# Deeper software pipeline for the two attention branches: scores run two steps ahead of the value products, with new slot counts, fill shares and DMA scratch size

A Trainium2 kernel in Tile, reviewed for correctness before it was run.

## The reference

~~~python
import jax, jax.numpy as jnp
from jax import lax
import numpy as np
D_MODEL = 1024
BATCH = 1
SEQ = 1024
DEPTH = 1
PLE_DIM = 256
HEAD_DIM = 64
FOX_HEADS = 8
SB_HEADS = 8
FOX_WIDTH = FOX_HEADS * HEAD_DIM
SB_WIDTH = SB_HEADS * HEAD_DIM
D_FF = 2816
Q_BLOCK = 128
EPS = 1e-6
FORGET_BIAS_INIT = 2.0
IN_SIZES = (FOX_WIDTH, FOX_WIDTH, FOX_WIDTH, FOX_HEADS, SB_WIDTH, SB_WIDTH, SB_WIDTH, D_MODEL, D_MODEL)
IN_WIDTH = 3 * FOX_WIDTH + FOX_HEADS + 3 * SB_WIDTH + 2 * D_MODEL
kernel_name = "hybrid_fox_stickbreak_macaron_ple"
def rms_norm(x, g):
    xf = x.astype(jnp.float32)
    y = xf * lax.rsqrt(jnp.mean(xf * xf, axis=-1, keepdims=True) + EPS)
    return (y * g.astype(jnp.float32)).astype(x.dtype)
def swiglu(h, w_gate, w_up, w_down):
    return (jax.nn.silu(h @ w_gate) * (h @ w_up)) @ w_down
def to_blocks(t):
    b, s = t.shape[0], t.shape[1]
    return jnp.moveaxis(t.reshape(b, s // Q_BLOCK, Q_BLOCK, *t.shape[2:]), 1, 0)
def from_blocks(t):
    nb, b = t.shape[0], t.shape[1]
    return jnp.moveaxis(t, 0, 1).reshape(b, nb * Q_BLOCK, -1)
def forgetting_attention(q, k, v, log_f):
    s_len = q.shape[1]
    scale = HEAD_DIM ** -0.5
    F = jnp.cumsum(log_f, axis=1)
    Fk = jnp.transpose(F, (0, 2, 1))[:, :, None, :]
    kpos = jnp.arange(s_len)
    qpos = kpos.reshape(s_len // Q_BLOCK, Q_BLOCK)
    def one_block(args):
        qi, Fi, pi = args
        logits = jnp.einsum('bqhd,bkhd->bhqk', qi, k).astype(jnp.float32) * scale
        logits = logits + jnp.transpose(Fi, (0, 2, 1))[..., None] - Fk
        mask = pi[:, None] >= kpos[None, :]
        logits = jnp.where(mask, logits, -jnp.inf)
        w = jax.nn.softmax(logits, axis=-1)
        return jnp.einsum('bhqk,bkhd->bqhd', w.astype(v.dtype), v)
    out = lax.map(one_block, (to_blocks(q), to_blocks(F), qpos))
    return from_blocks(out)
def stick_breaking_attention(q, k, v):
    s_len = q.shape[1]
    scale = HEAD_DIM ** -0.5
    kpos = jnp.arange(s_len)
    qpos = kpos.reshape(s_len // Q_BLOCK, Q_BLOCK)
    def one_block(args):
        qi, pi = args
        z = jnp.einsum('bqhd,bkhd->bhqk', qi, k).astype(jnp.float32) * scale
        mask = kpos[None, :] < pi[:, None]
        log_beta = jax.nn.log_sigmoid(z)
        log_1m = jnp.where(mask, jax.nn.log_sigmoid(-z), 0.0)
        after = lax.cumsum(log_1m, axis=3, reverse=True) - log_1m
        a = jnp.where(mask, jnp.exp(log_beta + after), 0.0)
        return jnp.einsum('bhqk,bkhd->bqhd', a.astype(v.dtype), v)
    out = lax.map(one_block, (to_blocks(q), qpos))
    return from_blocks(out)
def split_columns(t):
    outs, start = [], 0
    for size in IN_SIZES:
        outs.append(t[..., start:start + size])
        start += size
    return outs
def setup_inputs(seed: int = 0) -> dict:
    key = jax.random.key(seed)
    ks = jax.random.split(key, 24)
    def w(k, shape, fan_in):
        return jax.random.normal(k, shape, jnp.float32) * (fan_in ** -0.5)
    def gain(k, shape):
        return 1.0 + 0.05 * jax.random.normal(k, shape, jnp.float32)
    L = DEPTH
    return {
        "x": jax.random.normal(ks[0], (BATCH, SEQ, D_MODEL), jnp.float32),
        "p": jax.random.normal(ks[1], (DEPTH, BATCH, SEQ, PLE_DIM), jnp.float32),
        "ffn1_norm": gain(ks[2], (L, D_MODEL)),
        "ffn1_w_gate": w(ks[3], (L, D_MODEL, D_FF), D_MODEL),
        "ffn1_w_up": w(ks[4], (L, D_MODEL, D_FF), D_MODEL),
        "ffn1_w_down": w(ks[5], (L, D_FF, D_MODEL), D_FF),
        "mix_norm": gain(ks[6], (L, D_MODEL)),
        "w_in": w(ks[7], (L, D_MODEL, IN_WIDTH), D_MODEL),
        "forget_bias": FORGET_BIAS_INIT + 0.1 * jax.random.normal(ks[8], (L, FOX_HEADS), jnp.float32),
        "q_norm": gain(ks[9], (L, HEAD_DIM)),
        "k_norm": gain(ks[10], (L, HEAD_DIM)),
        "w_branch_fox": w(ks[11], (L, FOX_WIDTH, D_MODEL), FOX_WIDTH),
        "w_branch_sb": w(ks[12], (L, SB_WIDTH, D_MODEL), SB_WIDTH),
        "w_out": w(ks[13], (L, D_MODEL, D_MODEL), D_MODEL),
        "ffn2_norm": gain(ks[14], (L, D_MODEL)),
        "ffn2_w_gate": w(ks[15], (L, D_MODEL, D_FF), D_MODEL),
        "ffn2_w_up": w(ks[16], (L, D_MODEL, D_FF), D_MODEL),
        "ffn2_w_down": w(ks[17], (L, D_FF, D_MODEL), D_FF),
        "ple_norm": gain(ks[18], (L, D_MODEL)),
        "w_ple_gate": w(ks[19], (L, D_MODEL, D_MODEL), D_MODEL),
        "w_ple_proj": w(ks[20], (L, PLE_DIM, D_MODEL), PLE_DIM),
    }
def reference(x, p, ffn1_norm, ffn1_w_gate, ffn1_w_up, ffn1_w_down, mix_norm, w_in,
              forget_bias, q_norm, k_norm, w_branch_fox, w_branch_sb, w_out,
              ffn2_norm, ffn2_w_gate, ffn2_w_up, ffn2_w_down, ple_norm,
              w_ple_gate, w_ple_proj):
    b, s_len, _ = x.shape
    for i in range(DEPTH):
        x = x + 0.5 * swiglu(rms_norm(x, ffn1_norm[i]), ffn1_w_gate[i], ffn1_w_up[i], ffn1_w_down[i])
        h = rms_norm(x, mix_norm[i])
        fq, fk, fv, f_logit, sq, sk, sv, g_fox, g_sb = split_columns(h @ w_in[i])
        fq = rms_norm(fq.reshape(b, s_len, FOX_HEADS, HEAD_DIM), q_norm[i])
        fk = rms_norm(fk.reshape(b, s_len, FOX_HEADS, HEAD_DIM), k_norm[i])
        fv = fv.reshape(b, s_len, FOX_HEADS, HEAD_DIM)
        log_f = jax.nn.log_sigmoid((f_logit + forget_bias[i]).astype(jnp.float32))
        y_fox = forgetting_attention(fq, fk, fv, log_f)
        sq = sq.reshape(b, s_len, SB_HEADS, HEAD_DIM)
        sk = sk.reshape(b, s_len, SB_HEADS, HEAD_DIM)
        sv = sv.reshape(b, s_len, SB_HEADS, HEAD_DIM)
        y_sb = stick_breaking_attention(sq, sk, sv)
        merged = (jax.nn.sigmoid(g_fox) * (y_fox @ w_branch_fox[i])
                  + jax.nn.sigmoid(g_sb) * (y_sb @ w_branch_sb[i]))
        x = x + merged @ w_out[i]
        x = x + 0.5 * swiglu(rms_norm(x, ffn2_norm[i]), ffn2_w_gate[i], ffn2_w_up[i], ffn2_w_down[i])
        x = x + jax.nn.sigmoid(rms_norm(x, ple_norm[i]) @ w_ple_gate[i]) * (p[i] @ w_ple_proj[i])
    return x
_drawn_inputs = setup_inputs
def setup_inputs(seed=0):
    import zlib
    import numpy as np
    out = dict(_drawn_inputs(seed))
    spreads = {}
    factors = {'ffn1_norm': 2.688,
     'forget_bias': 33.536,
     'q_norm': 7.221,
     'k_norm': 7.121,
     'ffn2_norm': 3.37,
     'ple_norm': 56.208}
    for name, (base, spread) in spreads.items():
        noise = np.random.default_rng([zlib.crc32(name.encode()), seed]).standard_normal(out[name].shape)
        drawn = base * np.exp(spread * noise) if base else spread * noise
        out[name] = __import__('jax').numpy.asarray(drawn.astype(out[name].dtype))
    for name, factor in factors.items():
        out[name] = (out[name] * factor).astype(out[name].dtype)
    return out
~~~

## The kernel before

This version passed the check below.

Parts that the change does not touch are left out, as marked.

~~~python
from contextlib import ExitStack
from itertools import chain as seq, islice
import types
import concourse.bass as bass
import concourse.tile as tile
from concourse import mybir
from concourse._compat import with_exitstack
from concourse.masks import make_identity
F32 = mybir.dt.float32
F32R = mybir.dt.float32r
BF16 = mybir.dt.bfloat16
AF = mybir.ActivationFunctionType
ALU = mybir.AluOpType
AX = mybir.AxisListType
NOSYNC = mybir.DependencyInfo(mybir.DependencyClass.NoSync, mybir.DependencyReason.DATA)
P = 128
S = 1024
D = 1024
FF = 2816
KD = D // P
NT = S // P
NF = FF // 256
HD = 64
NH = 8
EPS = 1e-6
BIG = 1e30
PSUM = {"sc": 3, "pt": 2, "av": 1, "pf": 2}
BUFS = {"X": 2, "H": 4, "RAW": 2, "WH": 3, "WL": 3, "T": 4, "GF": 2, "RN": 2,
        "Q": 2, "KH": 2, "KL": 2, "Y": 2, "PT": 5}
FQ, FK, FV, FL, SQ, SK, SV, GFOX, GSB = 0, 512, 1024, 1536, 1544, 2056, 2568, 3080, 4104
@with_exitstack
def tile_hybrid_decoder_layer(
    ctx: ExitStack,
    tc: tile.TileContext,
    x, p, ffn1_norm, ffn1_w_gate, ffn1_w_up, ffn1_w_down, mix_norm, w_in, forget_bias,
    q_norm, k_norm, w_branch_fox, w_branch_sb, w_out, ffn2_norm, ffn2_w_gate, ffn2_w_up,
    ffn2_w_down, ple_norm, w_ple_gate, w_ple_proj, out,
):
    nc = tc.nc
    cp = ctx.enter_context(tc.tile_pool(name="const", bufs=1))
    st = ctx.enter_context(tc.tile_pool(name="stats", bufs=4))
    sb = ctx.enter_context(tc.tile_pool(name="sb", bufs=2))
    pp = ctx.enter_context(tc.tile_pool(name="pp", bufs=2, space=bass.MemoryType.PSUM))
    dp = ctx.enter_context(tc.tile_pool(name="dram", bufs=1, space=bass.MemoryType.DRAM))
    uid = [0]
    def nm(s):
        uid[0] += 1
        return f"{s}_{uid[0]}"
    def slot(tag, shape, dt=F32):
        pad = -shape[-1] % 16
        t = sb.tile([*shape[:-1], shape[-1] + pad], dt, tag=tag, bufs=BUFS[tag], name=nm(tag))
        return t[:, :, :shape[-1]] if pad else t
    def stat(shape, tag, bufs=4):
        return st.tile(shape, F32, tag=tag, bufs=bufs, name=nm(tag))
    ring = [0, 0, 0]
    def bank(tag):
        return pp.tile([P, 512], F32, tag=tag, bufs=PSUM[tag], name=nm("ps"))
# ... lines 58 to 63 left out
    last = {}
    manual = [False]
    def pe(ins):
        order("pe", ins)
    def order(key, ins):
        prev = last.get(key)
        if prev is not None and not manual[0]:
            tc.add_manual_dep(ins.ins, prev.ins.name, NOSYNC, reason="order")
        last[key] = ins
    def f(ap):
        return ap.bitcast(F32)
    def run(steps):
        for _ in steps:
            pass
    def weave(steps, side):
        done = 0
        for _ in steps:
            done += 1
            for call in side.pop(done, ()):
                call()
        assert not side
    def split(hi, lo, src, eng_hi, eng_lo, ordered=False):
        a = nc.scalar.copy(hi, src) if eng_hi is nc.scalar else eng_hi.tensor_copy(hi, src)
        b = eng_lo.tensor_sub(lo, src, f(hi))
        if ordered:
            order("act" if eng_hi is nc.scalar else "dve", a)
            order("dve", b)
    def wload(pieces, nk, n, tags=("WH", "WL"), eng_lo=nc.gpsimd):
        return wsplit(wraw_load(pieces, nk, n), nk, n, tags, eng_lo)
    def wraw_load(pieces, nk, n, tag="RAW"):
        raw = slot(tag, [P, nk, n])
        c = 0
# ... lines 96 to 99 left out
        return raw
    def wsplit(raw, nk, n, tags=("WH", "WL"), eng_lo=nc.gpsimd):
        hi = whigh(raw, nk, n, tags[0])
        return hi, wlow(raw, hi, nk, n, tags[1], eng_lo)
# ... lines 104 to 107 left out
    def wlow(raw, hi, nk, n, tag, eng_lo=nc.gpsimd):
# ... lines 109 to 111 left out
        else:
            parts = [(slice(None), slice(i * nk // 2, (i + 1) * nk // 2)) for i in range(2)]
        for part in parts:
            ins = eng_lo.tensor_sub(lo[part], raw[part], f(hi[part]))
            if eng_lo is nc.gpsimd:
                order("wl", ins)
        return lo
    def kp(w):
        return w.rearrange("(k p) n -> p k n", p=P)
    identf = cp.tile([P, P], F32, name="identf")
    make_identity(nc, identf[:])
    mask_fox = cp.tile([P, P], F32, name="mask_fox")
    nc.gpsimd.memset(mask_fox[:], 0.0)
    nc.gpsimd.affine_select(mask_fox[:], mask_fox[:], [[-1, P]], ALU.is_ge, -BIG, base=0, channel_multiplier=1)
    mask_sb = cp.tile([P, P], F32, name="mask_sb")
    nc.gpsimd.memset(mask_sb[:], 0.0)
    nc.gpsimd.affine_select(mask_sb[:], mask_sb[:], [[-1, P]], ALU.is_ge, 1.0, base=-1, channel_multiplier=1)
    mhalf = cp.tile([P, 16], F32, name="mhalf")
    nc.vector.memset(mhalf[:], -0.5)
    xd = dp.tile([S, D], F32, name="x_mid")
    pd = dp.tile([S, D], F32, name="p_proj")
    yd = dp.tile([8, P, S], F32, name="y_pairs")
    gd = dp.tile([16, P, S], F32, name="gates")
    fd = dp.tile([NH, S], F32, name="forget_sums")
    ad = [dp.tile([NF, P, 7, 512], F32, name=f"hidden_{i}") for i in range(2)]
    def norm_begin(X, gain, first=None):
        if first is None:
            gB = slot("PT", [P, D])
            nc.sync.dma_start(gB[:], gain.partition_broadcast(P))
        else:
            gB = first["g"]
        return {"x": X, "g": gB, "hi": slot("H", [P, KD, 512], F32R), "lo": slot("H", [P, KD, 512], F32R), "h": {}, "r": {}}
    def combo_begin(X, gain, first=None, row=False):
        if first is None:
            gB = slot("PT", [P, D])
# ... lines 147 to 161 left out
    def busy(n):
# ... lines 163 to 167 left out
        for _ in range(n):
            pe(nc.tensor.matmul(ps[:], zero[0][:, 0:P], zero[0][:], start=True, stop=True))
    def norm_pre(N, t, tag="PT"):
        norm_stat(N, t, tag)
        norm_mul(N, t)
    def norm_stat(N, t, tag, first=False):
        xt = N["x"][:, t, :]
        h = N["h"][t] = slot(tag, [P, D])
# ... lines 176 to 217 left out
    def finished(X, dst, half, t):
        row = half * 512 + t * P
        nc.sync.dma_start(dst[row:row + P, :], X[half][:, t, :])
    def products(F, rest=()):
        F.load(2)
        for i in range(2):
# ... lines 224 to 291 left out
    HOMES = {"12": "X", 3: ("T",) * 4, 5: "H", 6: "H", 7: "X", 4: "X"}
    UP_TAGS = {"raw": {0: ("RAW", "RAW"), 1: ("WH", "WH"), 2: ("RAW", "RAW"), 3: ("WH", "WH"), 4: ("KH", "KL")}, "sum": {1: "WH", 2: "KL", 3: "KL"}, "w": ("Q", "Q", "KH", "KH"), "hl": ("WL", "WL", "WL", "KL") + ("PT",) * 4 + ("WL", "WL", "WL", "PT"), "B": HOMES}
    PR = ((0, 0, (0, 0)), (1, 1, (0, 0)), (4, 2, (0, 1)), (3, 3, (1, 1)), (6, 4, (0, 1)), (5, 5, (1, 1)), (2, 6, (1, 0)))
# ... lines 295 to 303 left out
    def make_down(wdown, hid, chunks, scale, sum_tags):
        D_ = {}
        OP = {}
        A_ = {}
# ... lines 308 to 393 left out
    def make_up(N, src, nm_, tags, first_fn, first_done=None, over=None):
        B = {}
# ... lines 396 to 400 left out
        def load(n):
            W[n] = {"r": [slot(t, [P, 4, 256]) for t in tags["raw"].get(n, (("WH", "WH"), ("KH", "KL"))[n % 2])]}
            for kh in range(2):
                nc.sync.dma_start(W[n]["r"][kh][:], src(n)[:, 4 * kh:4 * kh + 4, :])
        def part(n, m):
            r = W[n]["r"]
            one, two = slice(0, P), slice(P, 256)
# ... lines 408 to 487 left out
        C = {"w": {}, "t1": {}}
# ... lines 489 to 552 left out
    def ffn(N, wg, wu, wd, resid, hid, tags, entry, tail):
        wsrc = [kp(w[0]) for w in (wg, wu)]
        wdown = wd[0].rearrange("(j k p) n -> k p j n", k=2, p=P)
        LA = 4
        nm_ = 2 * NF
        seqn = up_order(nm_)
        U = make_up(N, lambda n: wsrc[n % 2][:, :, n // 2 * 256:n // 2 * 256 + 256], nm_, tags, AF.Silu)
        E = U.E
# ... lines 561 to 599 left out
        with tc.manual_schedule():
# ... lines 601 to 621 left out
            X = [slot("X", [P, 4, D]) for _ in range(2)]
# ... lines 623 to 654 left out
        manual[0] = False
    def wload_nat(w, cols, tags=(("WH", "WL"), ("WH", "WL")), eng_lo=nc.gpsimd):
        n = sum(b - a for a, b in cols)
        return [wload([kp(w)[:, 4 * kh:4 * kh + 4, a:b] for a, b in cols], 4, n, tags[kh], eng_lo) for kh in range(2)]
    ALT = (("T", "GF"), ("T", "RN"))
    win = w_in[0]
    hT = []
    lfs = cp.tile([P, NT, NH], F32, name="log_f")
    NAT = (("WH", "WL"), ("WH", "WL"))
# ... lines 664 to 710 left out
    def fox_qk_units(pair, cell, tags=NAT, sq_tag="PT", new_bank=fill_bank):
        add_load(cell, lambda: mix_nat([(FQ + pair * P, FQ + pair * P + P), (FK + pair * P, FK + pair * P + P)], tags))
        def unit(t):
# ... lines 714 to 720 left out
            N = cell["n"][half]
# ... lines 722 to 735 left out
    def fill_stacks(stacks, ps, cs, gain=None):
        Q, KH, KL = stacks
# ... lines 738 to 746 left out
    def fox_stack_units(cell, hh, out_cell, new_bank=fill_bank, pause=1.5):
        def unit(half):
# ... lines 749 to 751 left out
            N = cell["n"][half]
            ps = new_bank()
            for q in range(4):
                pe(nc.tensor.transpose(ps[:, q * P:(q + 1) * P], N[:, q, hh].rearrange("p s d -> p (s d)"), identf[:]))
                yield 0.109
            fill_stacks(out_cell["st"], ps, cs, gqk)
            yield pause
        return [(0.436 + pause, unit(0)), (0.436 + pause, unit(1))]
    def sb_stack_units(head, out_cell):
        c0 = head * HD
        add_load(out_cell, lambda: wload([kp(win)[:, :, SQ + c0:SQ + c0 + HD], kp(win)[:, :, SK + c0:SK + c0 + HD]], KD, P))
        def unit(half):
            weights(out_cell)
            if half == 0:
                out_cell["st"] = new_stacks()
            ps = bank("pf")
            yield from feat_steps(ps, half, out_cell["w"])
            fill_stacks(out_cell["st"], ps, slice(half * 512, half * 512 + 512))
        return [(24 * 0.216, unit(0)), (24 * 0.216, unit(1))]
    def g_units(m, new_bank=fill_bank):
        cell = {}
        add_load(cell, lambda: wload([kp(win)[:, :, GFOX + m * P:GFOX + m * P + P]], KD, P))
        def unit(half):
            ps = new_bank()
            yield from feat_steps(ps, half, weights(cell))
            g = slot("PT", [P, 512])
            order("act", nc.scalar.activation(g[:], ps[:], AF.Sigmoid))
            nc.sync.dma_start(gd[m, :, half * 512:half * 512 + 512], g[:])
        return [(24 * 0.216, unit(0)), (24 * 0.216, unit(1))]
    def p_units(d, pT, new_bank):
        cell = {}
        add_load(cell, lambda: wload([kp(w_ple_proj[0])[:, :, d * 512:d * 512 + 512]], 2, 512))
        def fetch():
            weights(cell, 1)
            for k in range(2):
                pT[k] = slot("RAW", [P, S])
                nc.sync.dma_start(pT[k][:], p[0, 0, k * P:(k + 1) * P, :])
            return
            yield
        def operand(k):
            if k == 0:
                pT["t"] = slot("X", [P, 2, 2, S], F32R)
            split(pT["t"][:, k, 0, :], pT["t"][:, k, 1, :], pT[k][:], nc.scalar, nc.vector)
            return
            yield
        def unit(t):
            w = weights(cell)
            ps = new_bank()
            n = 0
            for a, b in ((0, 0), (1, 0), (0, 1)):
                for k in range(2):
                    pe(nc.tensor.matmul(ps[:], pT["t"][:, k, a, t * P:(t + 1) * P], w[b][:, k, :], start=(n == 0), stop=(n == 5)))
                    n += 1
                    yield 0.216
            if t % 2 == 0:
                cell["o"] = slot("PT", [P, 2, 512])
            o = cell["o"]
            nc.scalar.copy(o[:, t % 2, :], ps[:])
# ... lines 810 to 813 left out
    def forget_logs(wk):
# ... lines 815 to 831 left out
        nc.vector.scalar_tensor_tensor(y, y, 0.0, acc, ALU.min, ALU.subtract)
        run = wk[:, 5, :].rearrange("p (a b) -> p a b", a=NT)
        nc.vector.tensor_copy(run[:, 0, :], lfs[:, 0, :])
        for i in range(1, NT):
            nc.vector.tensor_add(run[:, i, :], run[:, i - 1, :], lfs[:, i, :])
        return run
    def forget_sums(run):
        to = slot("GF", [P, 2, P])
        tri, ones = to[:, 0, :], to[:, 1, :]
        nc.gpsimd.memset(ones, 1.0)
        nc.gpsimd.affine_select(tri, ones, [[1, P]], ALU.is_ge, 0.0, base=0, channel_multiplier=-1)
        ps = [bank("sc"), bank("sc")]
        for i in range(NT):
            o = ps[i // 4][0:NH, (i % 4) * P:(i % 4 + 1) * P]
            if i:
                pe(nc.tensor.matmul(o, run[:, i - 1, :], ones, start=True, stop=False))
            pe(nc.tensor.matmul(o, lfs[:, i, :], tri, start=(i == 0), stop=True))
        fs = slot("PT", [NH, 2, 512])
        for i in range(2):
            nc.scalar.activation(fs[:, i, :], ps[i][0:NH, :], AF.Copy, scale=-1.0)
        nc.sync.dma_start(fd[:], fs[:].rearrange("p a b -> p (a b)"))
    def seg(n):
        return (1, n) if n <= 512 else (2, n // 2)
    def scan(*args):
        order("dve", nc.vector.tensor_tensor_scan(*args))
    def pop(upto=None):
        while pend and (upto is None or pend[0][:2] <= upto):
            pend.pop(0)[2]()
            if upto is None:
                break
    pend = []
    def scores(step, fill):
        step["pr"] = []
        Q, KH, KL = step["st"]["st"]
        fox = step["fox"]
        for i in (2 * step["c"], 2 * step["c"] + 1):
            n = (i + 1) * P
            na, w = seg(n)
            d0 = n - P
            T = slot("T", [P, S])
            if fox:
                m = stat([P, 3], "m")
                l = stat([P, 1], "l")
                fb = step["fb"]["t"]
                nc.gpsimd.tensor_add(T[:, d0:n], fb[:, d0:n], mask_fox[:])
                nm_ = 0
            else:
                G = slot(("GF", "RN")[i % 2], [P, S])
            for a in range(na):
                c0, c1 = a * w, (a + 1) * w
                ps = bank("sc")
                q = Q[:, i * P:(i + 1) * P]
                pe(nc.tensor.matmul(ps[:, :w], q, KH[:, c0:c1], start=True, stop=False))
                pe(nc.tensor.matmul(ps[:, :w], q, KL[:, c0:c1], start=False, stop=True))
                if fox:
                    for x0, x1, add in ((c0, min(c1, d0), fb), (max(c0, d0), c1, T)):
                        if x0 < x1:
                            nc.vector.tensor_tensor_reduce(T[:, x0:x1], add[:, x0:x1], ps[:, x0 - c0:x1 - c0], -1.0, m[:, nm_ - 1:nm_] if nm_ else 3e38, ALU.add, ALU.min, m[:, nm_:nm_ + 1])
                            nm_ += 1
                else:
                    nc.scalar.activation(G[:, c0:c1], ps[:, :w], AF.Sigmoid, scale=-(HD ** -0.5))
                    nc.scalar.activation(T[:, c0:c1], ps[:, :w], AF.Sigmoid, scale=HD ** -0.5)
            if fox:
                nc.scalar.activation(T[:, :n], T[:, :n], AF.Exp, bias=m[:, nm_ - 1:nm_], scale=-1.0, accum_out=l[:])
                nc.vector.reciprocal(l[:], l[:])
                nc.gpsimd.tensor_mul(T[:, :n], T[:, :n], l[:].broadcast_to([P, n]))
            else:
                nc.gpsimd.affine_select(T[:, d0:n], T[:, d0:n], [[-1, P]], ALU.is_ge, 0.0, base=-1, channel_multiplier=1)
                def part(kp, T=T, G=G, n=n, d0=d0):
                    c0 = kp * 256
                    c1 = min(c0 + 256, n)
                    z0 = max(c0, 1)
                    if c1 == n:
                        z1 = max(d0, 1)
                        g = G[:, z1:n][:, ::-1]
                        scan(g, g, mask_sb[:, z1 - d0:P][:, ::-1], 1.0, ALU.mult, ALU.max)
                        if z0 < d0:
                            g = G[:, z0:d0][:, ::-1]
                            scan(g, g, g, G[:, d0:d0 + 1], ALU.mult, ALU.bypass)
                        c1 = n - 1
                    else:
                        g = G[:, z0:c1][:, ::-1]
                        scan(g, g, g, G[:, c1:c1 + 1], ALU.mult, ALU.bypass)
                    nc.gpsimd.tensor_mul(T[:, c0:c1], T[:, c0:c1], G[:, c0 + 1:c1 + 1])
                part(step["c"])
                pend.extend((step["id"], -kp, lambda kp=kp, part=part: part(kp)) for kp in range(step["c"] - 1, -1, -1))
                pend.sort(key=lambda e: e[:2])
                pop()
            step["pr"].append(T)
            fill()
    def apply(step, fill):
        c = step["c"]
        v2 = step["v"]["v"]
        hd = step["head"] % 4
        av = bank("av")
        pts = {}
        def transposes(kpair):
            width = 512 if kpair < c else 384
            ps = bank("pt")
            for kb in (2 * kpair, 2 * kpair + 1):
                for j in range(2):
                    if kb == 2 * c + 1 and j == 0:
                        continue
                    col = (kb % 2) * 256 + (j * P if kb < 2 * c + 1 else 0)
                    pe(nc.tensor.transpose(ps[:, col:col + P], step["pr"][j][:, kb * P:(kb + 1) * P], identf[:]))
            pt = slot("PT", [P, 2, 512], F32R)
            high = nc.scalar.copy(pt[:, 0, :width], ps[:, :width])
            low = nc.vector.tensor_sub(pt[:, 1, :width], ps[:, :width], f(pt[:, 0, :width]))
            if not step["fox"]:
                order("dve", low)
                order("act", high)
            pts[kpair] = pt
        def values(kpair):
            pt = pts[kpair]
            mm = []
            for kb in (2 * kpair, 2 * kpair + 1):
                for b in range(2):
                    c0 = (kb % 2) * 256
                    if kb < 2 * c + 1:
                        mm.append((av[:, 0:256], v2[:, kb, hd, :], pt[:, b, c0:c0 + 256]))
                    else:
                        mm.append((av[:, P:256], v2[:, kb, hd, :], pt[:, b, c0:c0 + P]))
            if kpair == c:
                mm = [mm[0], mm[2], mm[3], mm[1]]
            for i, (o, lh, r) in enumerate(mm):
                pe(nc.tensor.matmul(o, lh, r, start=(kpair == c and i == 0), stop=(kpair == 0 and i == 3)))
        def turn_and_scan(kpair):
            transposes(kpair)
            pop()
            pop((step["id"], 2 - kpair))
            fill()
        pop((step["id"], 1 - c))
        turn_and_scan(c)
        for kpair in range(c - 1, -1, -1):
            turn_and_scan(kpair)
            if kpair + 2 <= c:
                values(kpair + 2)
        if c:
            values(1)
        fill()
        values(0)
        Y = step["y"]
        hh = step["head"] % 2
        ys = Y["t"][hh * HD:(hh + 1) * HD, c * 256:(c + 1) * 256]
        nc.scalar.copy(ys, av[HD:P, :256])
        nc.vector.tensor_add(ys, av[0:HD, :256], ys)
        if hh == 1 and c == 3 and step["last"] is False:
            nc.sync.dma_start(yd[Y["idx"]], Y["t"][:])
    FOX_PAIRS = [2, 3, 0, 1]
    mx = {}
    NG = 6
    def mix_start():
        mx["v"], mx["qk"] = {}, {}
        mx["u1"] = v_units(FV + 256, NH, mx["v"], wide_bank)
        tags = (("T", "Y"), ("T", "Y"))
        mx["u2"] = fox_qk_units(FOX_PAIRS[0], mx["qk"], tags, "KH", wide_bank)
        q0 = FOX_PAIRS[0] * P
        pieces = [[kp(win)[:, 4 * kh:4 * kh + 4, a:a + n] for a, n in cols] for cols in (((FV + 256, 256 + NH),), ((FQ + q0, P), (FK + q0, P))) for kh in range(2)]
        raws = {}
        N, Xs = [], []
        def gate_out(n, i, e):
            nc.sync.dma_start(gd[2 * n + i].rearrange("p (h n) -> p h n", h=2), e[:])
        def load_qk(i):
            if i == 0:
                raws["qk"] = [wraw_load(pieces[2 + kh], 4, 256, ("KH", "KL")[kh]) for kh in range(2)]
        cycle = ("WL", "WL", "WL", "Q", "Q", "PT")
        hl = ["WL", "WL", "WL", "KL"] + ["PT"] * 4 + ["WL", "WL", "WL", "PT"]
        hl += [cycle[k % 6] for k in range(12, 7 * NG - 6)] + ["WL", "WH", "WH", "Q"]
        tags_g = {"raw": UP_TAGS["raw"], "sum": UP_TAGS["sum"], "w": UP_TAGS["w"], "hl": hl, "t1": "X",
                  "B": {"12": "H", 3: "H", 5: ("Y", "Y", "PT", "PT"), 6: ("T",) * 4, 7: "X", 4: "X"}}
        F = make_up(N, lambda n: kp(win)[:, :, GFOX + n * 256:GFOX + n * 256 + 256], NG, tags_g, AF.Sigmoid, gate_out, load_qk)
        E = F.E
        def evict(n, m, ps):
            if m == 1:
                E[n] = [slot(t, [P, 2, 512]) for t in ("GF", "RN")]
            e1, e2 = E[n]
            if m == 1:
# ... lines 1009 to 1025 left out
        def begin(i, X):
            if not Xs:
                Xs.extend(X)
            up_begin(N, X, mix_norm[0], F, i)
        def end():
            up_first(N, F)
            seqn = up_order(NG)
            L = len(seqn)
            for s, (n, m) in enumerate(seqn):
# ... lines 1035 to 1038 left out
                if s == L - 16:
                    raws["v"] = [wraw_load(pieces[kh], 4, 256 + NH, "PT") for kh in range(2)]
                elif s == L - 5:
                    mx["v"]["w"] = [wsplit(raws["v"][kh], 4, 256 + NH, ("T", "WL")) for kh in range(2)]
                elif s == L - 2:
                    mx["qk"]["w"] = [wsplit(raws["qk"][kh], 4, 256, tags[kh]) for kh in range(2)]
            for cell in loads[:2]:
                cell[1] = None
            B0, B1 = N[0]["B"], (F.B["12"], F.B[3])
            hT.extend([lambda a, k: B0[k // 4][:, a, k % 4, :], lambda a, k: B1[k // 4][:, a, k % 4, :]])
            for _, g in mx["u1"]:
                run(g)
        return types.SimpleNamespace(begin=begin, step=lambda i, t: up_step(N, Xs, xd, F, i, t), end=end)
    def attention():
        fox_pairs = FOX_PAIRS
# ... lines 1054 to 1060 left out
        def run_all(units):
            for _, g in units:
                run(g)
        def mix(u, v):
            k = len(v) // len(u)
            r = []
            for i, a in enumerate(u):
                r.append(a)
                r += v[i * k:(i + 1) * k if i < len(u) - 1 else len(v)]
            return r
        u1, u2 = mx["u1"], mx["u2"]
# ... lines 1072 to 1076 left out
        p0, p1 = p_units(0, pT, any_bank), p_units(1, pT, any_bank)
        wk = slot("KL", [P, 6, NT * NH])
        sums = forget_logs(wk)
        run_all(p0[:1] + u2)
# ... lines 1081 to 1089 left out
        s14, g15, s15 = sst(14), g_units(15), sst(15)
        fox_branch = fox_branch_units()
        f = [fst(h) for h in range(1, 8)]
        fill = [mix(f[0], qk1[:7]),
                qk1[7:] + vx[:1] + f[1][:1] + vx[1:4] + f[1][1:],
                mix(f[2], vx[4:] + uq2[:3]),
                uq2[3:] + g12[:1] + f[3][:1] + g12[1:] + f[3][1:],
                mix(f[4], uq3[:6]),
                uq3[6:] + vy[:1] + f[5][:1] + vy[1:4] + f[5][1:],
                mix(f[6], vy[4:] + g13[:1]),
                g13[1:] + s8,
                s9 + vz[:2],
                vz[2:5] + s10,
                vz[5:] + s11,
                s12 + g14[:1],
                g14[1:] + s13,
                s14 + g15[:1],
                g15[1:] + s15,
                fox_branch[:7]]
        fbs = [{} for _ in range(8)]
        def load_fb(h):
            if h < 8:
                head = fox_pairs[h // 2] * 2 + h % 2
                fbs[h]["t"] = slot("GF", [P, S])
                nc.sync.dma_start(fbs[h]["t"][:], fd[head].partition_broadcast(P))
        load_fb(0)
        ys = {}
        prev = None
        for h in range(16):
            fox = h < 8
            if h % 2 == 0:
                idx = fox_pairs[h // 2] if fox else 4 + (h - 8) // 2
                ys[h // 2] = {"t": slot("Y", [P, S]), "idx": idx}
            head = ys[h // 2]["idx"] % 4 * 2 + h % 2
            v = (vf1, vf0, vs0, vs1)[h // 4]
            load_fb(h + 1)
            total = sum(u[0] for u in fill[h])
            state = [0.0, 0.0, 0]
            share = (7 / 22, 4 / 22, 5 / 22, 6 / 22) if fox else (0.22, 0.2, 0.3, 0.28)
            gens = [u[1] for u in fill[h]]
            def take(last=False):
                state[0] += total * share[state[2]] / (7, 4, 5, 6)[state[2]]
                while gens and (last or state[1] < state[0]):
                    cost = next(gens[0], None)
                    if cost is None:
                        gens.pop(0)
                    else:
                        state[1] += cost
            for c in range(4):
                y0, y1 = Y_AT.get((h, c), ((), ()))
                split_y(*y0)
                load_y(*y1)
                step = {"fox": fox, "c": c, "head": head, "st": stacks[h], "v": v, "y": ys[h // 2], "last": h == 15, "id": 4 * h + c}
                if fox:
                    step["fb"] = fbs[h]
                state[2] = c
                scores(step, take)
                if prev is not None:
                    apply(prev, take)
                prev = step
            take(True)
        rest = seq(*[g for _, g in fox_branch[7:]])
        apply(prev, lambda: run(islice(rest, 6)))
        run(rest)
        yt = ys[7]["t"]
        for half in range(2):
            cs = slice(half * 512, half * 512 + 512)
            split(yT[1][0][:, 3, cs], yT[1][1][:, 3, cs], yt[:, cs], nc.scalar, nc.vector)
    yT = []
    A = []
    Y_AT = {(14, 0): ((), range(4)), (14, 3): ((0, 1), (4, 5)), (15, 0): ((2, 3), (6,)), (15, 1): ((4, 5, 6), ())}
    Y_ = {}
    def load_y(*ks):
        for k in ks:
            if k == 0:
                Y_["t"] = slot("X", [P, 4, S])
            nc.sync.dma_start(Y_["t"][:, k % 4, :], yd[k])
    def split_y(*ks):
        for k in ks:
            g, i = divmod(k, 4)
            if i == 0:
                yT.append((slot("H", [P, 4, S], F32R), slot("H", [P, 4, S], F32R)))
            hi, lo = yT[g]
            split(hi[:, i, :], lo[:, i, :], Y_["t"][:, i, :], nc.scalar, nc.vector, True)
    def branch_steps(ps, g, m, half, w):
        i = 0
        for k in range(4):
            for a, b in ((0, 0), (0, 1), (1, 0)):
                pe(nc.tensor.matmul(ps[:], w[a][:, k, :], yT[g][b][:, k, half * 512:half * 512 + 512], start=(i == 0), stop=(i == 11)))
                i += 1
                yield 0.216
    def gated(dst, ps, gate, m, half):
        nc.sync.dma_start(dst, gd[gate * KD + m, :, half * 512:half * 512 + 512])
        nc.vector.tensor_mul(dst, dst, ps[:])
    def fox_branch_units():
        cells = [{} for _ in range(5)]
        for m in range(5):
            add_load(cells[m], lambda m=m: wload([kp(w_branch_fox[0])[:, :, m * P:(m + 1) * P]], 4, P))
        def unit(m, half):
            if half == 0:
                A.append(slot(("Q", "KH", "KL", "Y", "GF")[m], [P, S]))
            a = A[m]
            ps = bank("pf")
            yield from branch_steps(ps, 0, m, half, weights(cells[m]))
            gated(a[:, half * 512:half * 512 + 512], ps, 0, m, half)
        return [(12 * 0.216, unit(m, half)) for m in range(5) for half in range(2)]
    X = [slot("X", [P, 4, D]) for _ in range(2)]
    N = []
    def first_entry(F):
# ... lines 1199 to 1201 left out
        nc.scalar.activation(stat([P, 1], "ss")[:], mhalf[:, 0:1], AF.Silu)
        N.append(combo_begin(X[0], ffn1_norm[0], row=True))
        N.append(combo_begin(X[1], None, N[0]))
        busy(0)
        spread(N[0]["g"])
# ... lines 1207 to 1212 left out
        for t in range(4):
            norm_stat(N[0], t, ("PT", "WL", "WL", "PT")[t], True)
            norm_mul(N[0], t)
        busy(4)
# ... lines 1217 to 1229 left out
        norm_mul(N[1], 0)
        norm_stat(N[1], 2, "PT")
        norm_mul(N[1], 1)
        F.prep(0, 5)
        norm_stat(N[1], 3, "PT")
        F.prep(0, 4)
        F.plain(0, 0, (1,), False)
        norm_mul(N[1], 2)
        F.a(0)
# ... lines 1239 to 1242 left out
        products(F, (2, 3))
    tags = {"raw": {1: ("KH", "KL")}, "sum": {}, "w": ("Q", "Q", "KH", "KL"), "hl": ("WL", "WL", "WL", "WH") + ("PT",) * 4 + ("WL", "WL", "WL", "PT"), "B": HOMES}
    ffn(N, ffn1_w_gate, ffn1_w_up, ffn1_w_down, x[0], ad[0], tags, first_entry, mix_start())
    gqk = cp.tile([P, 1], F32, name="gqk")
# ... lines 1247 to 1250 left out
    od = dp.tile([4, P, 7, 512], F32, name="branch_sums")
    xm = dp.tile([S, D], F32, name="x_mix")
    for m in range(5, KD):
        w = wload([kp(w_branch_fox[0])[:, :, m * P:(m + 1) * P]], 4, P)
        A.append(slot(("RN", "Q", "KH")[m - 5], [P, S]))
        for half in range(2):
            ps = bank(("sc", "sc", "sc", "pf", "pt", "pf")[2 * (m - 5) + half])
            run(branch_steps(ps, 0, m, half, w))
            gated(A[m][:, half * 512:half * 512 + 512], ps, 0, m, half)
    oproj = make_down(w_out[0].rearrange("(j k p) n -> k p j n", k=2, p=P), od, [(0, 4)], 1.0, ("WH", "PT"))
    Xm = [slot("X", [P, 4, D]) for _ in range(2)]
    gs = {}
# ... lines 1263 to 1292 left out
    N = []
    def second_entry(F):
# ... lines 1295 to 1298 left out
        oproj.wd_block(0, 1, 1, ("WL", "WL"))
        s12 = block_sums(od[3], gs[6], gs[7], ("PT", "PT"), nc.vector)
        oproj.load_hid(0, 2, s12[:, 1:2, :])
        for i in range(7):
# ... lines 1303 to 1322 left out
    PLE_W = (NAT + ALT, (("WH", "WL"), ("T", "GF"), ("T", "RN"), ("PT", "PT")))
    pl = {"w": {}, "raw": {}, "p": {}}
    def ple_load(d, qs):
        for q in qs:
            pl["raw"][d, q] = wraw_load([kp(w_ple_gate[0])[:, 2 * q:2 * q + 2, d * 512:d * 512 + 512]], 2, 512, ("Y", "RAW")[q // 2])
    def ple_split(d, qs):
        for q in qs:
            pl["w"][d, q] = wsplit(pl["raw"].pop((d, q)), 2, 512, PLE_W[d][q])
    def ple_high(d, qs):
        for q in qs:
            pl["w"][d, q] = whigh(pl["raw"][d, q], 2, 512, PLE_W[d][q][0])
    def ple_low(d, q):
        hi = pl["w"][d, q]
        pl["w"][d, q] = hi, wlow(pl["raw"].pop((d, q)), hi, 2, 512, PLE_W[d][q][1])
    def ple_p(d, g):
        r = pl["p"][d, g] = slot("KL", [P, 2, 512])
        nc.sync.dma_start(r[:], pd[g * 256:(g + 1) * 256, d * 512:d * 512 + 512].rearrange("(t q) n -> q t n", q=P))
    def ple_steps(d, t):
        if t % 2 == 0 and (d, t) != (1, 6):
            ple_p(*divmod(4 * d + t // 2 + 1, 4))
        o = slot(("Q", "KH")[t % 2], [P, 512])
        for c0, c1 in ((0, 256), (256, 384), (384, 512)) if (d, t) == (1, 7) else ((0, 512),):
            cs = slice(c0, c1)
# ... lines 1346 to 1348 left out
            for a, b in ((0, 0), (1, 0), (0, 1)):
                for k in range(KD):
                    pe(nc.tensor.matmul(ps, hT[t // 4](a, k)[:, (t % 4) * P:(t % 4 + 1) * P], pl["w"][d, k // 2][b][:, k % 2, cs], start=(i == 0), stop=(i == 23)))
                    i += 1
                    yield 0.216
            nc.scalar.activation(o[:, cs], ps, AF.Sigmoid)
            nc.vector.tensor_mul(o[:, cs], o[:, cs], pl["p"][d, t // 2][:, t % 2, cs])
            nc.vector.tensor_add(o[:, cs], o[:, cs], X[t // 4][:, t % 4, os])
            nc.sync.dma_start(out[0, t * P:(t + 1) * P, os], o[:, cs])
    def ple_start():
        nxt = []
        calls = {3: lambda: ple_load(0, (0, 1)), 4: lambda: ple_split(0, (0, 1)), 5: lambda: ple_load(0, (2, 3)), 6: lambda: ple_high(0, (2, 3))}
        def begin(i, X_):
            if i == 3:
                X.extend(X_)
                nxt.append(norm_begin(X_[0], ple_norm[0]))
                nxt.append(norm_begin(X_[1], ple_norm[0], nxt[0]))
            if i in calls:
                calls[i]()
        def step(i, t):
            if i == 4:
                norm_stat(nxt[0], t, ("PT", "PT", "KH", "KL")[t])
            elif i == 5:
                norm_mul(nxt[0], t)
            elif i == 6:
                if t == 3:
                    norm_post(nxt[0], 2, ps1)
                norm_stat(nxt[1], t, ("GF", "RN", "KH", "KL")[t])
                if t:
                    if t < 3:
# ... lines 1379 to 1382 left out
        def end():
            norm_mul(nxt[1], 2)
            norm_mul(nxt[1], 3)
            hT.extend(halves(nxt))
            ple_p(0, 0)
            side = posts(nxt[1], (8, 32, 56, 80), ps2)
            side[100] = [lambda: ple_load(1, (0, 1))]
            side[124] = [lambda: ple_load(1, (2, 3))]
            for i in range(4):
                side[148 + 11 * i] = [lambda i=i: ple_split(1, (i,))]
            weave(seq(*[ple_steps(0, t) for t in range(NT)]), side)
        return types.SimpleNamespace(begin=begin, step=step, end=end)
    X, hT = [], []
    tail = ple_start()
    ffn(N, ffn2_w_gate, ffn2_w_up, ffn2_w_down, xm, ad[1], UP_TAGS, second_entry, tail)
    for t in range(NT):
        run(ple_steps(1, t))
_INS = ["x", "p", "ffn1_norm", "ffn1_w_gate", "ffn1_w_up", "ffn1_w_down", "mix_norm", "w_in",
        "forget_bias", "q_norm", "k_norm", "w_branch_fox", "w_branch_sb", "w_out", "ffn2_norm",
        "ffn2_w_gate", "ffn2_w_up", "ffn2_w_down", "ple_norm", "w_ple_gate", "w_ple_proj"]
_OUTS = [((1, 1024, 1024), "float32")]
def kernel(**inputs):
    import numpy as _np
    import concourse.bacc as _bacc
    import concourse.tile as _tile
    from concourse import mybir as _mybir
    from concourse.bass_utils import run_bass_kernel_spmd as _run
    nc = _bacc.Bacc("TRN2", target_bir_lowering=False, num_devices=1, dynamic_dma_scratch_size=4096)
    arrays, args = {}, []
    for name in _INS:
        a = _np.ascontiguousarray(_np.swapaxes(inputs[name], 2, 3) if name == "p" else inputs[name])
        arrays[f"in_{name}_dram"] = a
        args.append(nc.dram_tensor(f"in_{name}_dram", a.shape, _mybir.dt.from_np(a.dtype), kind="ExternalInput").ap())
    for i, (shape, dtype) in enumerate(_OUTS):
        dt = _mybir.dt.from_np(_np.dtype(dtype))
        args.append(nc.dram_tensor(f"out_{i}_dram", shape, dt, kind="ExternalOutput").ap())
    with _tile.TileContext(nc) as tc:
        tile_hybrid_decoder_layer(tc, *args)
    r = _run(nc, [arrays], core_ids=[0])
    got = tuple(r.results[0][f"out_{i}_dram"] for i in range(len(_OUTS)))
    return got[0]
~~~

## The change

The attention loop now lets the score rows run two query blocks ahead of transposition and value accumulation, instead of one. `scores` and `apply` become generators, so rows and transposes interleave on TensorE, and the stick-breaking scans all go through the `pend` queue. Two more `T` slots hold the extra probability tiles. One `PT` slot and part of the software-DMA scratch are given up for them, and the filler matmuls are redistributed over the new call counts.

~~~diff
--- before.py
+++ after.py
@@ -24,10 +24,10 @@
 NH = 8
 EPS = 1e-6
 BIG = 1e30
 PSUM = {"sc": 3, "pt": 2, "av": 1, "pf": 2}
-BUFS = {"X": 2, "H": 4, "RAW": 2, "WH": 3, "WL": 3, "T": 4, "GF": 2, "RN": 2,
-        "Q": 2, "KH": 2, "KL": 2, "Y": 2, "PT": 5}
+BUFS = {"X": 2, "H": 4, "RAW": 2, "WH": 3, "WL": 3, "T": 6, "GF": 2, "RN": 2,
+        "Q": 2, "KH": 2, "KL": 2, "Y": 2, "PT": 4}
 FQ, FK, FV, FL, SQ, SK, SV, GFOX, GSB = 0, 512, 1024, 1536, 1544, 2056, 2568, 3080, 4104
 @with_exitstack
 def tile_hybrid_decoder_layer(
     ctx: ExitStack,
@@ -854,18 +854,18 @@
         return (1, n) if n <= 512 else (2, n // 2)
     def scan(*args):
         order("dve", nc.vector.tensor_tensor_scan(*args))
     def pop(upto=None):
-        while pend and (upto is None or pend[0][:2] <= upto):
+        n = 1 + (len(pend) > 5)
+        while pend and (n if upto is None else pend[0][:2] <= upto):
             pend.pop(0)[2]()
-            if upto is None:
-                break
+            n -= 1
     pend = []
     def scores(step, fill):
         step["pr"] = []
         Q, KH, KL = step["st"]["st"]
         fox = step["fox"]
-        for i in (2 * step["c"], 2 * step["c"] + 1):
+        def row(i):
             n = (i + 1) * P
             na, w = seg(n)
             d0 = n - P
             T = slot("T", [P, S])
@@ -876,9 +876,9 @@
                 nc.gpsimd.tensor_add(T[:, d0:n], fb[:, d0:n], mask_fox[:])
                 nm_ = 0
             else:
                 G = slot(("GF", "RN")[i % 2], [P, S])
-            for a in range(na):
+            for a in range(na) if fox else range(na - 1, -1, -1):
                 c0, c1 = a * w, (a + 1) * w
                 ps = bank("sc")
                 q = Q[:, i * P:(i + 1) * P]
                 pe(nc.tensor.matmul(ps[:, :w], q, KH[:, c0:c1], start=True, stop=False))
@@ -912,14 +912,16 @@
                     else:
                         g = G[:, z0:c1][:, ::-1]
                         scan(g, g, g, G[:, c1:c1 + 1], ALU.mult, ALU.bypass)
                     nc.gpsimd.tensor_mul(T[:, c0:c1], T[:, c0:c1], G[:, c0 + 1:c1 + 1])
-                part(step["c"])
-                pend.extend((step["id"], -kp, lambda kp=kp, part=part: part(kp)) for kp in range(step["c"] - 1, -1, -1))
+                pend.extend((step["id"], -kp, lambda kp=kp, part=part: part(kp)) for kp in range(step["c"], -1, -1))
                 pend.sort(key=lambda e: e[:2])
-                pop()
             step["pr"].append(T)
             fill()
+        for i in (2 * step["c"], 2 * step["c"] + 1):
+            pop()
+            row(i)
+            yield
     def apply(step, fill):
         c = step["c"]
         v2 = step["v"]["v"]
         hd = step["head"] % 4
@@ -961,12 +963,14 @@
             pop((step["id"], 2 - kpair))
             fill()
         pop((step["id"], 1 - c))
         turn_and_scan(c)
+        yield
         for kpair in range(c - 1, -1, -1):
             turn_and_scan(kpair)
             if kpair + 2 <= c:
                 values(kpair + 2)
+            yield
         if c:
             values(1)
         fill()
         values(0)
@@ -1104,18 +1108,18 @@
                 s12 + g14[:1],
                 g14[1:] + s13,
                 s14 + g15[:1],
                 g15[1:] + s15,
-                fox_branch[:7]]
+                fox_branch[:5]]
         fbs = [{} for _ in range(8)]
         def load_fb(h):
             if h < 8:
                 head = fox_pairs[h // 2] * 2 + h % 2
                 fbs[h]["t"] = slot("GF", [P, S])
                 nc.sync.dma_start(fbs[h]["t"][:], fd[head].partition_broadcast(P))
         load_fb(0)
         ys = {}
-        prev = None
+        prev = []
         for h in range(16):
             fox = h < 8
             if h % 2 == 0:
                 idx = fox_pairs[h // 2] if fox else 4 + (h - 8) // 2
@@ -1124,12 +1128,12 @@
             v = (vf1, vf0, vs0, vs1)[h // 4]
             load_fb(h + 1)
             total = sum(u[0] for u in fill[h])
             state = [0.0, 0.0, 0]
-            share = (7 / 22, 4 / 22, 5 / 22, 6 / 22) if fox else (0.22, 0.2, 0.3, 0.28)
+            share = (0.27, 0.19, 0.27, 0.27)
             gens = [u[1] for u in fill[h]]
             def take(last=False):
-                state[0] += total * share[state[2]] / (7, 4, 5, 6)[state[2]]
+                state[0] += total * share[state[2]] / (6, 7, 4, 5)[state[2]]
                 while gens and (last or state[1] < state[0]):
                     cost = next(gens[0], None)
                     if cost is None:
                         gens.pop(0)
@@ -1142,15 +1146,19 @@
                 step = {"fox": fox, "c": c, "head": head, "st": stacks[h], "v": v, "y": ys[h // 2], "last": h == 15, "id": 4 * h + c}
                 if fox:
                     step["fb"] = fbs[h]
                 state[2] = c
-                scores(step, take)
-                if prev is not None:
-                    apply(prev, take)
-                prev = step
+                rows = scores(step, take)
+                turns = apply(prev.pop(0), take) if len(prev) == 2 else iter(())
+                next(rows)
+                run(islice(turns, (1, 2, 1, 1)[c]))
+                run(rows)
+                run(turns)
+                prev.append(step)
             take(True)
-        rest = seq(*[g for _, g in fox_branch[7:]])
-        apply(prev, lambda: run(islice(rest, 6)))
+        rest = seq(*[g for _, g in fox_branch[5:]])
+        for step in prev:
+            run(apply(step, lambda: run(islice(rest, 6))))
         run(rest)
         yt = ys[7]["t"]
         for half in range(2):
             cs = slice(half * 512, half * 512 + 512)
@@ -1406,9 +1414,9 @@
     import concourse.bacc as _bacc
     import concourse.tile as _tile
     from concourse import mybir as _mybir
     from concourse.bass_utils import run_bass_kernel_spmd as _run
-    nc = _bacc.Bacc("TRN2", target_bir_lowering=False, num_devices=1, dynamic_dma_scratch_size=4096)
+    nc = _bacc.Bacc("TRN2", target_bir_lowering=False, num_devices=1, dynamic_dma_scratch_size=1024)
     arrays, args = {}, []
     for name in _INS:
         a = _np.ascontiguousarray(_np.swapaxes(inputs[name], 2, 3) if name == "p" else inputs[name])
         arrays[f"in_{name}_dram"] = a
~~~

## The check

The check is the build for the chip, then a run in the instruction-level simulator with its race detector on. The run must end, and the outputs must be finite and agree with the reference within bounds. The ways it can end:

A. it passes
B. a data race: two accesses to the same memory (SBUF, PSUM or DRAM) that nothing orders, a PSUM bank conflict among them
C. a semaphore race: a wait that different increments can meet, or an increment or clear that is not ordered with a wait and can change what the wait sees
D. deadlock or hang: instructions wait on each other for ever, whether the build finds the cycle, the simulator stops, or the run times out
E. NaN or inf turns up in an output or on the way
F. wrong values: finite, but they differ from the reference by more than the check allows
G. a read of memory that was never written or still holds another tile's data, or an access out of bounds
H. the build refuses the kernel: no space, an operand or instruction that the hardware rules do not allow, or a check of the builder such as low-precision accumulation
I. the chip stops the program with an error

## The review, before the run

**Generator order.** Each trip runs `next(rows)`, part of `turns`, the second row, then `run(turns)` to exhaustion. Applies therefore never overlap, and the single `av` bank is safe. The applied block is c' = 2, 3, 0, 1 for c = 0..3. Fill calls are 2 + (c'+1) + 1 = 6, 7, 4, 5, which matches `(6, 7, 4, 5)[state[2]]`. The last two steps are drained by `for step in prev`.

**T, 6 slots.** During trip s the tiles of s-2, s-1 and s are live, which is 3 × 2 = 6. Row 0 of s+1 needs a tile of s-2, whose last transpose is earlier in the code. This fits exactly with no forward wait.

**Scans and G.** `pend` is sorted by (id, -kp), so each row's parts run from high to low as the carried `G[:, c1:c1+1]` requires.
- From an empty queue, c=0 and c=1 end at 0. c=2 ends at 4. c=3 peaks at 8 and ends at 6.
- The next head's c=0 pops two first, ends at 2, and c=1 empties the queue. The pattern then repeats.
- The last part of step s is always popped before step s+2 writes its `GF` or `RN` tile, so two slots each suffice.
- Before `transposes(kpair)`, `pop((step["id"], 1 - c))` and `pop((step["id"], 2 - kpair))` force every part that is read. In the final drain, (63, 0) is popped at the turn of kpair 2, before it is needed.

**Late Y use.** `yd[6]` is now written in the apply of (13,3), which runs at (14,1). `load_y(6)` is at (15,0), and `yd[5]` is likewise written well before (14,3). The value slots also hold: `vf0` is last read at (8,1). `vz` follows `s9`, which should leave it later than that, since only 0.46 of the fill has run by then.

**H slots at (14,3).** `split_y(0, 1)` needs two `H` slots, apparently those of the first token half, last read by `s15` half 0. That point is 2/3 of `fill[14]`. The new shares give 0.27+0.19+0.27 = 0.73 by then, so the readers are emitted earlier and the ordered ACT copy cannot wait on later code.

**Fox branch.** The cut `[:5]` / `[5:]` falls between the halves of m=2, and `A[2]` exists before half 1 runs. `A[4]` in `GF` is written after all parts of step 63.

**PT, 4 slots.** In `apply` at most three `pt` tiles are live: 3, 2, 1, then 2, 1, 0. One filler tile makes four.
- The 12-long `hl` lists of both FFNs put PT at 4–7 and 11. With four slots the shortest reuse distance is 7 products, against 4 for `WL` already, so this holds.
- The gate projection in `mix_start` is the least trusted place. Product 5's home takes two PT slots, `raws["v"]` takes two from `L - 16` until the split at `L - 5`, and `cycle` takes one. That adds up to the old five.
- If those lifetimes really coincide, a later `hl` write waits on a split behind it and the build finds a cycle. `up_order` and the preparation code are hidden, so this stays open. The matched call counts and reworked shares suggest a schedule that was built and timed.

**Space.** PT and T each hold a 4×272 fp32 tile, 4352 bytes. The net cost is one such slot, and the scratch cut returns 3072, so 1280 bytes must come from slack. The visible tags sum to about 220160 before, plus a few KiB of constants and statistics. The new total is about 227 KB against 229376 - 1024 = 228352, which is tight but fits. Visible DMAs use `nc.sync`. The Trainium skill's DMA page says only GpSimd-issued DMAs keep descriptor rings in the SBUF carveout.

**PSUM and numerics.** There are still eight banks. Reversing the stick-breaking column halves changes only issue order; each half has its own bank and group. `m` and `l` are consumed inside their row. No formula changed.

Chances: A 60, B 4, C 1, D 22, E 1, F 5, G 2, H 4, I 1.

Forecast: A.

## The result

The version deadlocked.

~~~text
DeadlockException: Deadlock detected!
Tile RAW_744_6080 (needed by I-6081, InstDMACopy from kernel.py::98) is waiting for a slot of tag 'RAW' of pool 'sb' (bufs=2); all of that tag's slots are held by RAW_690_5453, RAW_707_5587.
Tile PT_706_5569 (needed by I-5570, InstTensorCopy from kernel.py::86) is waiting for a slot of tag 'PT' of pool 'sb' (bufs=4); all of that tag's slots are held by PT_644_5034, PT_645_5035, PT_702_5534, PT_703_5536.
If the tiles on a line above must be live at the same time, raise bufs= for their tag or give some of them another tag.
  line 1427, in kernel: with _tile.TileContext(nc) as tc:
~~~

## The repair

A later version passed the same check. Against the failing version:

~~~diff
--- before.py
+++ after.py
@@ -912,18 +912,19 @@
                     else:
                         g = G[:, z0:c1][:, ::-1]
                         scan(g, g, g, G[:, c1:c1 + 1], ALU.mult, ALU.bypass)
                     nc.gpsimd.tensor_mul(T[:, c0:c1], T[:, c0:c1], G[:, c0 + 1:c1 + 1])
                 pend.extend((step["id"], -kp, lambda kp=kp, part=part: part(kp)) for kp in range(step["c"], -1, -1))
                 pend.sort(key=lambda e: e[:2])
             step["pr"].append(T)
             fill()
         for i in (2 * step["c"], 2 * step["c"] + 1):
+            pop((step["id"] - 2, 0))
             pop()
             row(i)
             yield
     def apply(step, fill):
         c = step["c"]
         v2 = step["v"]["v"]
         hd = step["head"] % 4
         av = bank("av")
         pts = {}
@@ -996,19 +997,19 @@
         def gate_out(n, i, e):
             nc.sync.dma_start(gd[2 * n + i].rearrange("p (h n) -> p h n", h=2), e[:])
         def load_qk(i):
             if i == 0:
                 raws["qk"] = [wraw_load(pieces[2 + kh], 4, 256, ("KH", "KL")[kh]) for kh in range(2)]
         cycle = ("WL", "WL", "WL", "Q", "Q", "PT")
         hl = ["WL", "WL", "WL", "KL"] + ["PT"] * 4 + ["WL", "WL", "WL", "PT"]
         hl += [cycle[k % 6] for k in range(12, 7 * NG - 6)] + ["WL", "WH", "WH", "Q"]
         tags_g = {"raw": UP_TAGS["raw"], "sum": UP_TAGS["sum"], "w": UP_TAGS["w"], "hl": hl, "t1": "X",
-                  "B": {"12": "H", 3: "H", 5: ("Y", "Y", "PT", "PT"), 6: ("T",) * 4, 7: "X", 4: "X"}}
+                  "B": {"12": "H", 3: "H", 5: ("Y", "Y", "T", "T"), 6: ("T",) * 4, 7: "X", 4: "X"}}
         F = make_up(N, lambda n: kp(win)[:, :, GFOX + n * 256:GFOX + n * 256 + 256], NG, tags_g, AF.Sigmoid, gate_out, load_qk)
         E = F.E
         def evict(n, m, ps):
             if m == 1:
                 E[n] = [slot(t, [P, 2, 512]) for t in ("GF", "RN")]
             e1, e2 = E[n]
             if m == 1:
                 nc.scalar.copy(e1[:, 0, :], ps[:])
             elif m == 6:
~~~

## Which parts matter

Each of these was run through the same check:

- only the part of the repair at lines 921 to 921 (from `pop()`) of the failing version: deadlocked, as before
- only the part of the repair at lines 1005 to 1005 (from `"B": {"12": "H", 3: "H", 5: ("Y", "Y", "PT", "PT"), 6: ("T",) * 4, 7: `) of the failing version: passed the check

## Why

**The fault.** The change lowers tag `PT` from five slots to four in `BUFS`. The lines it breaks lie outside the attention code, in the gate projection set up by `mix_start`, and the change did not touch them. Three groups of `PT` tiles are live together there:

- two tiles for the home of product 5: `5: ("Y", "Y", "PT", "PT")`;
- two raw value-weight tiles, taken at `if s == L - 16:` by `raws["v"] = [wraw_load(pieces[kh], 4, 256 + NH, "PT") for kh in range(2)]` and read by the `wsplit` at `elif s == L - 5:`;
- one operand tile from `cycle = ("WL", "WL", "WL", "Q", "Q", "PT")`.

That is 2 + 2 + 1 = 5, which the old count held and the new one does not.

**Reading the message.** The names and numbers fit this list.

- `PT_644_5034` and `PT_645_5035` are two allocations with no instruction between them, as the home list would make. Only the gate projection's `tags_g` puts a home in `PT`.
- `PT_702_5534` and `PT_703_5536` leave room for one instruction between them. That fits two `wraw_load` calls with one piece each.
- `PT_706_5569` is needed by a copy at line 86, the high-part copy in `split`. Its caller is in lines left out; the `hl` list is the likely source of its tag.

**Code order.** All four holders are created before the waiter, since 644, 645, 702 and 703 come before 706. The split that reads the raw weights takes a high and a low tile for each half, four numbers from the shared `uid`. Only 704 and 705 lie between `PT_703` and `PT_706`, so that split cannot be finished before the waiter in code order. Hence `PT_703`, and probably `PT_702` too, is released only by code after the waiter.

The home of product 5 is needed until the last matrix has run its product 5, which is also likely to be later code. So the waiter most likely needs a slot that only later code frees, and that code does not get past the waiter.

**The RAW line.** In code order `RAW_690` precedes `PT_706`, `RAW_707` follows it, and `RAW_744` comes last. `RAW_744` waits for the readers of the first two. This looks like a consequence of the stall: a run that changed only a `PT` line cleared both lines of the message.

**The repair.** The line `5: ("Y", "Y", "T", "T")` moves two home tiles from `PT` to `T`. Alone it passed. `PT` demand at this point falls to 2 + 1 = 3. `T` now has six slots, and homes 5 and 6 take 2 + 4 of them. This is a cure, because the over-subscription is gone.

The added `pop((step["id"] - 2, 0))` has nothing to do with the failure. Alone it deadlocked as before, and the version without it passed. Putting `PT` back to five would also meet the count, but it needs room for one more slot (not run).

**Not settled.** The lines shown do not give `up_order`, the caller of the line 86 copy, the last reader of `PT_644` and `PT_645`, or the engine queue on which the cycle closes.

## On a chip

The build stopped in the tool's deadlock check, inside `with _tile.TileContext(nc) as tc:`, so there was no program to run on a chip. That rests on the tool message; nothing shown says what a program with the same slot waits would do on hardware.

## The review in hindsight

The review found the cause and then chose another letter. It named the gate projection as the least trusted place, listed the three groups of tiles, and wrote "That adds up to the old five." It also said what would follow: a later `hl` write waits on a split behind it and the build finds a cycle.

It then let the suspicion go with "The matched call counts and reworked shares suggest a schedule that was built and timed." Those counts belong to the attention loop. They say nothing about `mix_start`, whose tags the change left as they were.

The visible lines supported the overlap more strongly than "this stays open" allowed. The raw weights hold their slots from `L - 16` to `L - 5`, eleven steps. `cycle` asks for `PT` once in every six operand tiles, so at one operand tile per step a request is likely to fall in that window. Product 5 appears to recur for each of the `NG` matrices, so its home probably lives until near the end. Three groups that fill the old count exactly, with one slot removed, should have made D the forecast.

Its reasoning that the attention queue and the space would hold is borne out: the run that changed only the home line kept both and passed.

## What to carry to other kernels

When a change lowers the slot count of a shared tag, list every user of that tag in every phase of the kernel, not only the phase being rewritten, and add up those live together. If the sum exceeds the new count, ask which line frees a slot for the last user; if that line comes later in code than the user's own first write, and depends on that write or is held behind it by a fixed order such as `tc.manual_schedule`, expect a deadlock at build. Care shown in one phase is no evidence about a phase the change did not edit. A tag that has just been given more slots may take some of the load, as the passing run shows here.
